# A change to a kernel

A Trainium2 kernel in raw Bass. Each change is traced through the code before it is run; then its result is given, and at the end why.

## The inputs

From the reference program:

~~~python
D_MODEL = 1024
BATCH = 1
SEQ = 512
DEPTH = 1
CTX_LEN = 256
GRID_W = 64
D_MIX = D_MODEL
HEAD_DIM = 64
ATT_HEADS = 8
ATT_KV_HEADS = 2
GQA_GROUP = ATT_HEADS // ATT_KV_HEADS
D_ATT = ATT_HEADS * HEAD_DIM
D_ATT_KV = ATT_KV_HEADS * HEAD_DIM
ATT_SCALE = HEAD_DIM ** -0.5
ROPE_THETA = 10000.0
ROPE_PAIRS = HEAD_DIM // 4
Q_BLOCK = 128
RWKV_HEADS = 8
RWKV_HEAD = 64
D_RWKV = RWKV_HEADS * RWKV_HEAD
D_DECAY_LORA = 64
D_AAA_LORA = 64
D_GATE_LORA = 128
D_RWKV_IN = 3 * D_RWKV + D_DECAY_LORA + D_AAA_LORA + D_GATE_LORA
D_IN = D_ATT + 2 * D_ATT_KV + D_RWKV_IN
ATT_CUTS = (D_ATT, D_ATT + D_ATT_KV, D_ATT + 2 * D_ATT_KV)
RWKV_CUTS = (D_RWKV, 2 * D_RWKV, 3 * D_RWKV, 3 * D_RWKV + D_DECAY_LORA,
             3 * D_RWKV + D_DECAY_LORA + D_AAA_LORA)
N_EXPERTS = 16
CAPACITY_FACTOR = 2
D_EXPERT = D_MODEL
N_MOD = 6
LN_EPS = 1e-5
RMS_EPS = 1e-6
GN_EPS = 64e-5
L2_EPS = 1e-12
ALPHA = (2.0 * DEPTH) ** 0.25
BETA = (8.0 * DEPTH) ** -0.25
DEPTH_2 = 2
N_HEADS_DIL = 6
def setup_inputs(seed=0):
    out = dict(first_inputs(seed))
    for name, value in second_inputs(seed + 1).items():
        if name != "x":
            out[name + "_2"] = value
    return out
def setup_inputs(seed=0):
    import zlib
    import numpy as np
    out = dict(_drawn_inputs(seed))
    spreads = {}
    factors = {'q_gain': 8.0,
     'k_gain': 8.0,
     'decay_up': 8.0,
     'lnx_g': 4.031,
     'lnx_b': 8.0,
     'diff_subln_gain_2': 4.851}
    for name, (base, spread) in spreads.items():
        noise = np.random.default_rng([zlib.crc32(name.encode()), seed]).standard_normal(out[name].shape)
        drawn = base * np.exp(spread * noise) if base else spread * noise
        out[name] = __import__('jax').numpy.asarray(drawn.astype(out[name].dtype))
    for name, factor in factors.items():
        out[name] = (out[name] * factor).astype(out[name].dtype)
    return out
~~~

## The kernel

This version passes the check below. Parts that the changes do not touch are left out, as marked.

~~~python
from contextlib import ExitStack
import math
import numpy as np
import concourse.bass as bass
from concourse import mybir
F32 = mybir.dt.float32
F32R = mybir.dt.float32r
ALU = mybir.AluOpType
ACT = mybir.ActivationFunctionType
AX = mybir.AxisListType
P = 128
D = 1024
KD = D // P
T, TC = 512, 256
NT, NTC = T // P, TC // P
NTA = NT + NTC
NALL = T + TC
HD = 64
# ... lines 19 to 22 left out
NF = FF // P
# ... lines 24 to 26 left out
SLOT = 4096
RING = 4
NEG = -1.0e30
# ... lines 30 to 35 left out
    mid = 63
# ... lines 37 to 53 left out
    ones2 = np.kron(np.eye(2), np.ones((64, 64))).astype(np.float32)
# ... lines 55 to 62 left out
    mult = np.zeros(rel.shape)
    for w, dil in ((128, 1), (512, 4), (2048, 16)):
# ... lines 65 to 67 left out
    dil = np.stack([np.where(mult > 0, -a * rel + lnm, NEG) for a in sl(6)]).astype(np.float32)
    dif = np.stack([np.where(rel >= 0, -a * rel, NEG) for a in sl(4)]).astype(np.float32)
    bias = np.concatenate([dil, dif])
# ... lines 71 to 78 left out
    def past(self, *key):
        lane, n = self.known.get(key, ("pe", 0))
        assert not self.final or key in self.known, key
        return self.sems[lane], n
class Lane:
    def __init__(self, name, engine, sem, marks):
        self.name, self.engine, self.sem, self.marks = name, engine, sem, marks
        self.wait_ge = engine.wait_ge
        self.n = 0
    def did(self, ins, *key):
        self.n += 1
        if key:
            self.marks.now[key] = (self.name, self.n)
    def name_last(self, *key):
        self.marks.now[key] = (self.name, self.n)
    def own(self):
        return self.sem, self.n
def build(nc, a, out, known, final, upto, debug):
    ctx = ExitStack()
    marks = Marks(known, final)
    with ctx:
# ... lines 100 to 105 left out
        arena = ctx.enter_context(nc.sbuf_tensor("arena", [P, ARENA - RING_WORDS], F32))
# ... lines 107 to 115 left out
        banks = ctx.enter_context(nc.psum_tensor("banks", [P, 8, 512], F32))
# ... lines 117 to 122 left out
        def region(off, *shape):
            n = int(np.prod(shape))
            if off < RING_WORDS:
                assert off + n <= RING_WORDS, (off, shape)
                return shaped(ring[:, off:off + n], shape)
            assert off + n <= ARENA, (off, shape)
            return shaped(arena[:, off - RING_WORDS:off - RING_WORDS + n], shape)
# ... lines 130 to 150 left out
        past = marks.past
        V, S, TE, G = nc.vector, nc.scalar, nc.tensor, nc.gpsimd
        views = {"final_x": None}
        def program(l_):
# ... lines 155 to 188 left out
            def small(key, pairs, after=None, when=()):
                smalls[key] = (small_in[len(smalls)], 16 * len(pairs))
                if me.name == "sp":
                    for k in when:
                        me.wait_ge(*past(*k))
                    if after:
                        for e in ("pe", "act", "dve", "pool"):
                            me.wait_ge(*past("end", after, e))
                    for dst, src in pairs:
                        me.engine.dma_start(dst, src).then_inc(smalls[key][0], 16)
            def stage(name, fence=True, **fns):
                if me.name == "sp":
                    stages.append(name)
                    return
                fn = fns.get(me.name)
                if fn is not None:
                    if stages and fence:
                        for other in ("pe", "act", "dve", "pool"):
                            me.wait_ge(*past("end", stages[-1], other))
                    fn(me)
                me.name_last("end", name, me.name)
                stages.append(name)
            def split(l, name, v, unit, depth):
                x_, lo, hi, n = unit
                if l is act:
                    if n is not None:
                        l.wait_ge(ring_full[n[0] % RING], n[1])
                    if v >= depth:
                        l.wait_ge(*past(name, "used", v - depth))
                    l.did(S.activation(hi, x_, ACT.Copy).then_inc(l.sem, 1), name, "hi", v)
                else:
                    l.wait_ge(*past(name, "hi", v))
                    l.did(V.tensor_tensor(lo, x_, hi, ALU.subtract).then_inc(l.sem, 1), name, "lo", v)
# ... lines 222 to 226 left out
            def products(name, groups, act_extra=None, dve_extra=None, pool_fn=None, units=(), depth=2, fence=True, before=None, presplit=0, begun=None):
# ... lines 228 to 231 left out
                def f_pe(l):
                    for i, g in enumerate(groups):
                        if i >= 8:
                            l.wait_ge(*past(name, "read", i - 8))
                        if begun and i == 0:
                            for t in (2, 3):
                                l.wait_ge(*past(begun[1], "lo", t))
                        for n in g.get("loads", ()):
                            l.wait_ge(ring_full[n[0] % RING], n[1])
                        for k in g.get("have", ()):
                            l.wait_ge(*smalls[k])
                        for key in g.get("after", ()):
                            l.wait_ge(*past(*key))
                        if "unit" in g:
                            l.wait_ge(*past(name, "lo", g["unit"]))
                        bank = banks[:, i % 8, :]
                        ms = g["mms"]
                        for j, m in enumerate(ms):
                            if begun and i < begun[0]:
                                ins = TE.matmul(m[1](bank)[:, T // 2:T], m[2], m[3][:, T // 2:T], start=m[4], stop=m[5])
                            elif m[0] == "t":
                                ins = TE.transpose(m[1](bank), m[2], m[3])
                            else:
                                ins = TE.matmul(m[1](bank), m[2], m[3], start=m[4], stop=m[5])
                        l.did(ins.then_inc(l.sem, 1), name, "made", i)
                        if "name" in g:
                            l.name_last(*g["name"])
                        if "unit" in g:
# ... lines 260 to 265 stand in the diff
                        if before:
                            before(l)
                        for i, g in enumerate(groups):
# ... lines 269 to 271 left out
                            if g.get("first", (None,))[0] == who:
                                l.wait_ge(*past(name, "made", i))
# ... lines 274 to 422 left out
                    l.did(ins.then_inc(l.sem, 1), self.name, "rows", i)
# ... lines 424 to 572 left out
            def shift(l, j):
# ... lines 574 to 580 left out
                for t0, t1, o in ((0, T, 1), (T, NALL, 3)):
                    l.did(V.scalar_tensor_tensor(out=sft[:, j, t0:t1], in0=p[:, t0 + o:t1 + o], scalar=omu[:, j:j + 1],
# ... lines 583 to 589 stand in the diff
                sbs, pt, st = bufs
# ... lines 591 to 593 left out
                nset = 2 if lam is not None else 1
                full = width(0) == width(NT - 1)
# ... lines 596 to 607 left out
                by_cnt = {c: kg for kg, (_, c) in tb_of.items()}
                def sc_view(u, s, w):
# ... lines 610 to 642 stand in the diff
                                l.wait_ge(*past(name, "T", *by_cnt[c - 3]))
                            for m, (v, j) in enumerate(tiles(k)[4 * g:4 * g + 4]):
                                ins = TE.transpose(banks[:, b, m * P:(m + 1) * P], sb(2 * k + v)[:, j * P:(j + 1) * P], ident)
                            l.did(ins.then_inc(l.sem, 1), name, "turned", k, g)
                    def values(k):
# ... lines 648 to 653 stand in the diff
                            for v in range(2):
                                h = pairs[p][v]
                                po = HD * (h % 2)
# ... lines 657 to 684 stand in the diff
                        l.did(V.reciprocal(c[:, 4:4 + nset], c[:, 2:2 + nset]).then_inc(l.sem, 1), name, "R", u)
                        if nset == 2:
                            l.wait_ge(*l.own())
                            l.did(V.tensor_tensor(c[:, 5:6], c[:, 5:6], lam, ALU.mult).then_inc(l.sem, 1))
# ... lines 689 to 696 left out
                                                         op0=ALU.mult, op1=ALU.add).then_inc(l.sem, 1), name, "P", u)
                        else:
                            l.did(V.tensor_scalar(p1, p1, c[:, 4:5], None, ALU.mult).then_inc(l.sem, 1), name, "P", u)
# ... lines 700 to 711 left out
                                        l.wait_ge(*past(name, "turned", (u - NB) // 2, groups((u - NB) // 2)[-1]))
# ... lines 713 to 715 left out
                    for u in range(2 * N + lag):
                        if u < 2 * N:
# ... lines 718 to 722 left out
                                l.wait_ge(*past(name, "turned", k, groups(k)[-1]))
# ... lines 724 to 726 left out
                                                             op0=ALU.mult, op1=ALU.add).then_inc(l.sem, 1), name, "biased", u)
                            else:
                                v = sb(u).rearrange("p (s n) -> p s n", s=2)[:, :, 0:w]
                                l.did(V.scalar_tensor_tensor(out=v, in0=banks[:, sbank(u, 0):sbank(u, 0) + 2, 0:w], scalar=scale,
                                                             in1=bias(h, t).unsqueeze(1).to_broadcast([P, 2, w]),
                                                             op0=ALU.mult, op1=ALU.add).then_inc(l.sem, 1), name, "biased", u)
                        if u >= lag:
                            finish(u - lag)
                        if u < 2 * N:
                            l.wait_ge(*past(name, "biased", u))
# ... lines 737 to 742 stand in the diff
                        l.wait_ge(*past(name, "max", u))
                        c = cs(u)
                        for s in range(nset):
# ... lines 746 to 749 left out
                    def normal(u):
                        p1 = sb(u)[:, 0:width(units[u][1])]
                        l.wait_ge(*past(name, "R", u))
                        l.did(S.activation(p1, p1, ACT.Copy, scale=cs(u)[:, 4:5]).then_inc(l.sem, 1), name, "N", u)
                    def evac(k):
                        for g in groups(k):
# ... lines 756 to 772 stand in the diff
                                normal(2 * k - 1)
# ... lines 774 to 796 stand in the diff
                sbs = [m2.take(NALL) for _ in range(4)]
# ... lines 798 to 888 left out
                def score(h, t):
                    g = h // (NH // NKV)
                    p, hs = [h in pair for pair in PAIRED].index(True), slice(64 * g, 64 * g + 64)
                    q = qT[hs, p, t * P:(t + 1) * P]
                    return [[(q, kT[hs, 0:512], 0, 512), (q, kT[hs, 512:768], 512, 256)]]
# ... lines 894 to 903 left out
            def part_three():
# ... lines 905 to 982 left out
                def keys_pool(l):
# ... lines 984 to 992 left out
                    for j in range(4):
# ... lines 994 to 1000 stand in the diff
                    for j in range(4):
# ... lines 1002 to 1088 left out
                        l.did(ins.then_inc(l.sem, 1), ro, "squares", j)
# ... lines 1090 to 1094 left out
                        l.did(ins.then_inc(l.sem, 1), ro, "turned", t)
# ... lines 1096 to 1332 left out
                            l.did(ins.then_inc(l.sem, 1), co, "turned", d)
# ... lines 1334 to 1736 left out
                            l.did(ins.then_inc(l.sem, 1), wt, "made", t, hf)
# ... lines 1738 to 1748 left out
                            l.did(ins.then_inc(l.sem, 1), wt, "turned", t, hf)
# ... lines 1750 to 1807 left out
                              .then_inc(l.sem, 1), wt, "mixT", t)
# ... lines 1809 to 2018 left out
                            l.did(ins.then_inc(l.sem, 1), ex, "turned", q, hf)
# ... lines 2020 to 2194 left out
            def part_five():
# ... lines 2196 to 2256 left out
                        l.did(ins.then_inc(l.sem, 1), name, "turned", t, hf)
# ... lines 2258 to 2323 left out
                                                      ALU.subtract).then_inc(l.sem, 1), name, "lo", t)
# ... lines 2325 to 2346 left out
                    def f_pe(l):
                        if last:
                            return
                        for t in range(2 if done else 0, NT):
                            if t == NT - 1:
                                first_half(l, ahead[0], ahead[2], name)
                            turn_x(l, name, t)
# ... lines 2354 to 2356 left out
                        l.did(G.tensor_tensor(lo, w_, hi, ALU.subtract).then_inc(l.sem, 1), nxt, "lo", 0)
# ... lines 2358 to 2365 left out
                    def f_pe(l):
                        l.wait_ge(*smalls["open"])
                        l.wait_ge(*past(ex, "read_up", q))
                        l.did(TE.transpose(banks[:, 3, 0:98], grows[0:98, :], ident[0:98, 0:98]).then_inc(l.sem, 1), name, "gains")
                        for t in range(NT):
                            if t == 1:
                                l.wait_ge(*past(name, "gcols"))
                            if t >= 2:
                                l.wait_ge(*past(ex, "added", q, 2 * t + 1))
                            if t == NT - 1:
                                first_half(l, nxt, w_groups, name)
                            turn_x(l, name, t)
# ... lines 2378 to 2448 left out
                                                      ALU.subtract).then_inc(l.sem, 1), name, "lo", t)
# ... lines 2450 to 2470 left out
                        l.did(V.tensor_tensor(w_lo, w_, w_hi, ALU.subtract).then_inc(l.sem, 1), nxt, "lo", 0)
# ... lines 2472 to 2588 left out
                        l.did(V.tensor_tensor(dparts[d][1], diff[d], dparts[d][0], ALU.subtract).then_inc(l.sem, 1), sx, "lo", d)
# ... lines 2590 to 2630 left out
                        l.did(V.tensor_tensor(lo, x_, hi, ALU.subtract).then_inc(l.sem, 1), sx, "lo", v, name)
# ... lines 2632 to 2732 left out
                                l.did(ins.then_inc(l.sem, 1), sx, "P", p, v)
# ... lines 2734 to 2830 left out
                        def tile(u, t):
                            _, w_lo, w_hi, n = w_units[u]
                            for c in range(2):
                                f, ts = 2 * u + c, slice(t * P, (t + 1) * P)
                                for hf in range(2):
                                    ns = slice(hf * 512, (hf + 1) * 512)
                                    h_hi, h_lo = h_his[u][:, c, ts], hid_lo[:, f, ts]
                                    bank = banks[:, 2 * t + hf, :]
                                    TE.matmul(bank, h_hi, w_hi[:, c, ns], start=(f == 0), stop=False)
                                    TE.matmul(bank, h_hi, w_lo[:, c, ns], start=False, stop=False)
                                    ins = TE.matmul(bank, h_lo, w_hi[:, c, ns], start=False, stop=(f == NF - 1))
                            return ins
# ... lines 2843 to 2869 left out
                def mixer(l_, early, behind):
# ... lines 2871 to 2899 left out
                    for c0 in sorted(list(fm) + list(tm)):
# ... lines 2901 to 2916 left out
                        else:
                            width, v0 = tm[c0]
                            wide = max(width, 256)
                            for t in range(NT):
                                ts = slice(t * P, (t + 1) * P)
                                gs.append({"by": halves(len(gs)), "loads": [n], "unit": u,
                                           "read": copy_out(vt[:, t, v0:v0 + width], lambda b, width=width: b[:, 0:width]),
                                           "mms": three(lambda b, wide=wide: b[:, 0:wide],
                                                        [((hT_hi[:, k, ts], hT_lo[:, k, ts]), (hi[:, k, :], lo[:, k, :]))
                                                         for k in range(KD)])})
# ... lines 2927 to 2956 stand in the diff
                    wt = region(hT_at + 1536, 2, 1280)
                    after3, after2 = region(extra + 2560, 2, P), region(extra + 2560 + 2 * P, 2, 2 * P)
                    nb = nm + "stick"
                    where = {0: (0, 0, 0), 1: (1, 0, 512), 3: (1, 384, 896), 2: (2, 0, 1024)}
                    flat = lambda i: banks[:, 3 * (i % 2):3 * (i % 2) + 3, :].rearrange("p a b -> p (a b)")[:, 0:1280]
                    wo_src = a["w_out_2"][l_].rearrange("(k p) n -> p k n", p=P)
                    wos = [stream(wo_src[:, 4 * s_:4 * s_ + 4, :], (4, D)) for s_ in range(2)]
                    mix_hi, mix_lo = h_r(hT_at, KD, T), mix_r(mixT_at, KD, T)
                    on = nm + "out"
                    w_units, m_units = [], []
                    for u in range(KD // 2):
                        n = wos[u // 2][0]
                        at_ = (n[0] % RING) * SLOT + (u % 2) * 2 * D
# ... lines 2970 to 2985 stand in the diff
                            later = {3: [], 2: [(1, from_(3, 1))], 1: [(1, from_(2, 1)), (2, after3[:, i % 2, :])],
                                     0: [(1, from_(1, 1)), (2, after2[:, i % 2, :])]}
                            for s_ in (0, 1, 3, 2):
                                b, c, _ = where[s_]
# ... lines 2990 to 2997 left out
                            l.did(ins.then_inc(l.sem, 1), nb, "zc", i)
                        def values(h):
                            po = half(h)
                            l.wait_ge(*past(nb, "w", h))
                            if h >= 2:
                                l.wait_ge(*past(nb, "o", h - 2))
                            else:
                                l.wait_ge(*past(nb, "sub_var"))
                            for j in range(NT):
                                oj = where[j][2]
# ... lines 3008 to 3033 stand in the diff
                                l.wait_ge(*l.own())
                                l.did(S.activation(rs2, rs2, ACT.Exp, scale=-0.5).then_inc(l.sem, 1), nb, "sub_sd")
                            if i >= 1:
                                h = i - 1
                                l.wait_ge(*past(nb, "clamped", h))
                                l.did(S.activation(wt[:, h % 2, :], wt[:, h % 2, :], ACT.Exp).then_inc(l.sem, 1), nb, "exp", h)
                                if h:
# ... lines 3041 to 3048 stand in the diff
                        po = half(h)
                        l.did(S.activation(mixT[po:po + HD, 5 + h // 2, :], banks[po:po + HD, 6 + h % 2, :], ACT.Copy).then_inc(l.sem, 1), nb, "o", h)
                    def st_dve(l):
                        def mask(buf):
# ... lines 3053 to 3070 stand in the diff
                                l.did(V.tensor_tensor(two[:, 0:P], v[:, 640:768], v[:, 1024:1152], ALU.add).then_inc(l.sem, 1))
# ... lines 3072 to 3080 stand in the diff
                            if i >= 1:
                                h = i - 1
                                l.wait_ge(*past(nb, "zc", h))
                                if h >= 2:
                                    l.wait_ge(*past(nb, "pv", h - 2))
                                l.did(V.tensor_scalar(wt[:, h % 2, :], flat(h), 0.0, None, ALU.min).then_inc(l.sem, 1), nb, "clamped", h)
# ... lines 3087 to 3113 stand in the diff
                        l.name_last(on, "turned")
                        for u in (2, 3):
                            l.wait_ge(*past(on, "lo", u))
                        for t in range(NT):
                            if t == NT - 1:
                                turn_x(l, behind, 0)
                            tile(2, t)
                            if t == NT - 1:
# ... lines 3122 to 3128 stand in the diff
                opening(next(part))
                for l_ in range(2):
# ... lines 3131 to 3207 left out
~~~

## The check

Each version is built for the chip and then run in the instruction-level simulator with its race detector on. The run must end, and the outputs must be finite and agree with the reference within bounds. A version can fail by a data race, a semaphore race, a deadlock, NaN or inf, wrong values, a read of memory that it has not written, or a refusal by the build. The simulator fills memory that was never written with NaN and refuses most reads of bytes that still belong to an earlier tile. The race detector takes semaphore waits and drains, with what follows from them, as order. Queue order serves between TensorE's matmuls and transposes, except in the row-tile case below; on another engine it does not order a compute instruction's write after an earlier compute instruction's read, whatever the distance. It also counts as data races, when nothing orders them, two engines on one PSUM bank and 32-partition quadrant, reads included; two matmuls from different row tiles of one tiling mode into one bank and quadrant; and two Pool instructions in which different Q7 cores both read or both write the same 16 partitions, the cores being counted from each operand's start partition. A wait on an engine's compute instruction covers its earlier compute instructions. Most reads of SBUF or PSUM bytes last written under another tensor's name are refused, padding included.

## Change 1, to the kernel above

~~~diff
--- before.py
+++ after.py
@@ -260,6 +260,8 @@
                             l.name_last(name, "used", g["unit"])
                         for n in g.get("loads", ()):
                             l.name_last("freed", n[0])
+                        if "behind" in g:
+                            g["behind"](l)
                 def reader(who):
                     def f(l):
                         done = [presplit]
@@ -583,7 +585,8 @@
                                                  in1=tt[:, t0:t1], op0=ALU.mult, op1=ALU.add).then_inc(l.sem, 1), "shifted", j)
             products("w_in", groups, units=units, before=split_h)
             pass
-            def attention(name, pairs, width, score, val, dst, scale, bufs, bias=None, lam=None, need=(), mid=None, pool_fn=None):
+            def attention(name, pairs, width, score, val, dst, scale, bufs, bias=None, lam=None, need=(), mid=None, pool_fn=None,
+                          prior=None, ahead_of=None):
                 steps = [(p, t) for p in range(len(pairs)) for t in range(NT)]
                 N = len(steps)
                 units = [(pairs[p][e], t) for p, t in steps for e in range(2)]
@@ -610,33 +613,44 @@
                     if w > 512:
                         return banks[:, sbank(u, 0):sbank(u, 0) + 2, :].rearrange("p a b -> p (a b)")[:, 0:w]
                     return banks[:, sbank(u, s), 0:w]
-                def f_pe(l):
+                ahead = 4 if nset == 1 and not full else 2
+                def scores(l, k, which=(0, 1)):
+                    def free(u):
+                        if u >= ahead:
+                            l.wait_ge(*past(name, "max" if bias is not None else "E", u - ahead))
+                        elif prior:
+                            prior["bank"](l, u)
+                    if nset == 1:
+                        for v in range(2):
+                            free(2 * k + v)
+                    both = [[(sc_view(u, s, width(units[u][1]))[:, c:c + n], q, kk)
+                             for s, pieces in enumerate(score(*units[u])) for q, kk, c, n in pieces]
+                            for u in (2 * k, 2 * k + 1)]
+                    if nset == 2:
+                        order = [(v, m) for v in which for m in range(2)]
+                    else:
+                        order = [(v, m) for m in range(len(both[0])) for v in range(2)]
+                    for v, m in order:
+                        o, q, kk = both[v][m]
+                        if nset == 2 and m == 0:
+                            free(2 * k + v)
+                        ins = TE.matmul(o, q, kk, start=True, stop=True)
+                        if m == len(both[v]) - 1:
+                            l.did(ins.then_inc(l.sem, 1), name, "S", 2 * k + v)
+                def first_scores(l):
                     for k in need:
                         l.wait_ge(*smalls[k])
-                    def scores(k, which=(0, 1)):
-                        def free(u):
-                            if u >= ahead:
-                                l.wait_ge(*past(name, "max" if bias is not None else "E", u - ahead))
-                        if nset == 1:
-                            for v in range(2):
-                                free(2 * k + v)
-                        both = [[(sc_view(u, s, width(units[u][1]))[:, c:c + n], q, kk)
-                                 for s, pieces in enumerate(score(*units[u])) for q, kk, c, n in pieces]
-                                for u in (2 * k, 2 * k + 1)]
-                        if nset == 2:
-                            order = [(v, m) for v in which for m in range(2)]
-                        else:
-                            order = [(v, m) for m in range(len(both[0])) for v in range(2)]
-                        for v, m in order:
-                            o, q, kk = both[v][m]
-                            if nset == 2 and m == 0:
-                                free(2 * k + v)
-                            ins = TE.matmul(o, q, kk, start=True, stop=True)
-                            if m == len(both[v]) - 1:
-                                l.did(ins.then_inc(l.sem, 1), name, "S", 2 * k + v)
+                    scores(l, 0)
+                    if ahead == 4:
+                        scores(l, 1)
+                def f_pe(l):
+                    if not prior:
+                        first_scores(l)
                     def turn(k):
                         for v in range(2):
                             l.wait_ge(*past(name, "P", 2 * k + v))
+                        if prior and k == 0:
+                            prior["turn"](l)
                         for g in groups(k):
                             b, c = tb_of[k, g]
                             if c >= 3:
@@ -648,6 +662,8 @@
                         p, t = steps[k]
                         if t == 0 and p:
                             l.wait_ge(*past(name, "out", p - 1))
+                        elif t == 0 and prior:
+                            prior["values"](l)
                         for g in groups(k):
                             l.wait_ge(*past(name, "T", k, g))
                         for j in range(n_key[t]):
@@ -657,28 +673,28 @@
                                 ins = TE.matmul(banks[po:po + HD, 7, t * P:(t + 1) * P], val(h, j), pt[:, k % 2, v * n_key[t] + j, :],
                                                 start=(j == 0), stop=(j == n_key[t] - 1))
                         l.did(ins.then_inc(l.sem, 1), name, "pv", k)
-                    ahead = 4 if nset == 1 and not full else 2
-                    scores(0)
-                    if ahead == 4:
-                        scores(1)
                     for k in range(N + 2):
                         if nset == 2:
                             if 1 <= k < N:
-                                scores(k, (1,))
+                                scores(l, k, (1,))
                             if k + 1 < N:
-                                scores(k + 1, (0,))
+                                scores(l, k + 1, (0,))
                         elif ahead == 4:
                             if 1 <= k < N - 1:
-                                scores(k + 1)
+                                scores(l, k + 1)
                         elif 1 <= k < N:
-                            scores(k)
+                            scores(l, k)
                         if bias is None and 1 <= k <= N:
                             turn(k - 1)
                         if k >= 2:
                             values(k - 2)
+                        if k == N and ahead_of:
+                            ahead_of(l)
                         if bias is not None and 1 <= k <= N:
                             turn(k - 1)
                 def f_dve(l):
+                    if prior:
+                        prior["dve"](l)
                     def inverse(u):
                         l.wait_ge(*past(name, "E", u))
                         c = cs(u)
@@ -737,6 +753,12 @@
                             l.did(V.reduce_max(cs(u)[:, 0:nset], v, axis=AX.X, negate=True).then_inc(l.sem, 1), name, "max", u)
                         if 1 <= u <= 2 * N:
                             inverse(u - 1)
+                def out_(l, k):
+                    p, t = steps[k]
+                    if t == NT - 1:
+                        l.wait_ge(*past(name, "pv", k))
+                        for to, rows in dst(pairs[p]):
+                            l.did(S.activation(to, banks[rows, 7, :], ACT.Copy).then_inc(l.sem, 1), name, "out", p)
                 def f_act(l):
                     def weights(u):
                         w = width(units[u][1])
@@ -756,17 +778,15 @@
                             l.wait_ge(*past(name, "turned", k, g))
                             if k >= 2:
                                 l.wait_ge(*past(name, "pv", k - 2))
+                            elif prior:
+                                prior["evac"](l, k)
                             m = len(tiles(k)[4 * g:4 * g + 4])
                             l.did(S.activation(pt[:, k % 2, 4 * g:4 * g + m, :].rearrange("p a b -> p (a b)"),
                                                banks[:, tb_of[k, g][0], 0:m * P], ACT.Copy).then_inc(l.sem, 1), name, "T", k, g)
-                    def out_(k):
-                        p, t = steps[k]
-                        if t == NT - 1:
-                            l.wait_ge(*past(name, "pv", k))
-                            for to, rows in dst(pairs[p]):
-                                l.did(S.activation(to, banks[rows, 7, :], ACT.Copy).then_inc(l.sem, 1), name, "out", p)
                     if nset == 2:
                         for k in range(N + 3):
+                            if k == N + 1 and ahead_of:
+                                ahead_of(l)
                             if k < N:
                                 weights(2 * k)
                             if 1 <= k <= N:
@@ -774,23 +794,28 @@
                             if 2 <= k <= N + 1:
                                 evac(k - 2)
                             if k >= 3:
-                                out_(k - 3)
+                                out_(l, k - 3)
                             if k < N:
                                 weights(2 * k + 1)
                                 normal(2 * k)
+                            if k == 0 and prior:
+                                prior["act"](l)
                         return
                     for k in range(N + 2):
                         for v in range(2):
                             u = 2 * k + v
                             if mid is not None and u == 4:
                                 mid(l)
+                            if prior and u == 2:
+                                prior["act"](l)
                             if u < 2 * N:
                                 weights(u)
-                        if k >= 2:
-                            out_(k - 2)
+                        if k >= 2 and not (ahead_of and k == N + 1):
+                            out_(l, k - 2)
                         if 1 <= k <= N:
                             evac(k - 1)
-                stage(name, pe=f_pe, act=f_act, dve=f_dve, pool=pool_fn)
+                yield first_scores, lambda l: out_(l, N - 1)
+                stage(name, fence=prior is None, pe=f_pe, act=f_act, dve=f_dve, pool=pool_fn)
             def part_two():
                 hole = Stack(base.at, base.at + KD * NALL)
                 m2 = after_proj.branch()
@@ -994,7 +1019,8 @@
                         l.did(G.tensor_scalar(rkx[:, j, :], rkx[:, j, :], cols[:, 22 + j:23 + j], None, ALU.mult).then_inc(l.sem, 1), "rkx")
                     l.wait_ge(*past("gate_tanh"))
                     l.did(G.tensor_scalar(sft[:, 13, 0:T], sft[:, 13, 0:T], 0.5, 0.5, ALU.mult, ALU.add).then_inc(l.sem, 1), "gate")
-                views["attend"](lora_act, keys_pool)
+                for _ in views["attend"](lora_act, keys_pool):
+                    pass
                 def in_pe(l, n, d):
                     nm = f"rk{n}"
                     TE.matmul(banks[:, 2, :], sft[0:64, 12, tok(n, d)], up[0:64, d, :], start=True, stop=True)
@@ -2927,30 +2953,19 @@
                     yield nm, units[0], gs[0:2]
                     b_dil = [region(y_at_ + i * T, T) for i in range(4)] + [gt1[:, 0:T], gt1[:, T:D]]
                     small(nm + "bias", [(b_dil[i], a["k_bias"][i, :, 0:T]) for i in range(6)], after=f"mid{l_}a")
-                    products(nm, gs, units=units, fence=False, presplit=1, begun=(2, early))
                     pt = region(base.at + 4 * D, 2, 2 * NT, P)
                     b_dif = region(rest_end, 4, T)
-                    small(nm + "bias2", [(b_dif, a["k_bias"][6:10, :, 0:T].rearrange("h p n -> p h n"))], after=nm)
                     width = lambda t: P * (t + 1)
                     half = lambda h: HD * (h % 2)
                     rows_of = lambda h: slice(half(h), half(h) + HD)
                     def s_dil(h, t):
                         return [[(qk[rows_of(h), h // 2, t * P:(t + 1) * P], qk[rows_of(h), 3 + h // 2, 0:width(t)], 0, width(t))]]
-                    attention(nm + "dil", ((0, 1), (2, 3), (4, 5)), width, s_dil, lambda h, j: vt[:, j, h * HD:(h + 1) * HD],
-                              lambda pair: [(mixT[:, pair[0] // 2, :], slice(0, P))], HD ** -0.5,
-                              ([region(extra + i * T, T) for i in range(6)], pt, stats[:, 64:112].rearrange("p (a b) -> p a b", b=8)),
-                              bias=lambda h, t: b_dil[h][:, 384 - P * t:T], need=(nm + "bias",))
                     def s_dif(h, t):
                         out_ = []
                         for e in range(2):
                             hs = slice(half(h) + 32 * e, half(h) + 32 * e + 32)
                             out_.append([(qk[hs, 6 + h // 2, t * P:(t + 1) * P], qk[hs, 8 + h // 2, 0:width(t)], 0, width(t))])
                         return out_
-                    attention(nm + "dif", ((0, 1), (2, 3)), width, s_dif, lambda h, j: vt[:, j, 384 + h * HD:384 + (h + 1) * HD],
-                              lambda pair: [(mixT[:, 3 + pair[0] // 2, :], slice(0, P))], 32 ** -0.5,
-                              ([region(extra + i * D, D) for i in range(3)] + [region(y_at_ + i * D, D) for i in range(2)] + [region(hT_at + 2048, D)],
-                               pt, stats[:, 64:112].rearrange("p (a b) -> p a b", b=8)),
-                              bias=lambda h, t: b_dif[:, h, 384 - P * t:T], lam=lam[:, 4 + l_:5 + l_], need=(nm + "bias2",))
                     sq2 = region(y_at_, 2, T)
                     rs2 = region(y_at_ + 2 * T, 2, T)
                     sp = region(extra, 2, 1280)
@@ -2970,16 +2985,71 @@
                         w_units.append((region(at_, 2, D), ring_r(at_, 2, D), ffn_r(ytmp_at + ((1 - u) * 2 * D if u < 2 else 13312 + (u - 2) * 2 * D), 2, D), n))
                         ks = slice(2 * u, 2 * u + 2)
                         m_units.append((mixT[:, ks, :], mix_lo[:, ks, :], mix_hi[:, ks, :], None))
+                    def z(l, i):
+                        if i >= 2:
+                            l.wait_ge(*past(nb, "clamped", i - 2))
+                        elif i:
+                            l.wait_ge(*past(nm + "dif", "T", 7, 1))
+                        else:
+                            l.wait_ge(*past(nm + "dif", "max", 15))
+                        for s_ in (0, 1, 3, 2):
+                            b, c, _ = where[s_]
+                            n = T - s_ * P
+                            ins = TE.matmul(banks[:, 3 * (i % 2) + b, c:c + n], qk[rows_of(i), 13 + i // 2, s_ * P:(s_ + 1) * P],
+                                            qk[rows_of(i), 10 + i // 2, s_ * P:T], start=(s_ != 3), stop=True, skip_group_check=(s_ == 3))
+                        l.did(ins.then_inc(l.sem, 1), nb, "z", i)
+                    def softplus(l, i):
+                        l.wait_ge(*past(nb, "z", i))
+                        if i >= 2:
+                            l.wait_ge(*past(nb, "zc", i - 2))
+                        else:
+                            l.wait_ge(*past(nm + "dif", "turned", 6 + i, 1))
+                        l.did(S.activation(sp[:, i % 2, :], flat(i), ACT.Softplus).then_inc(l.sem, 1), nb, "ln", i)
+                    def stick_begin(l):
+                        if l is act:
+                            softplus(l, 0)
+                        else:
+                            z(l, 0)
+                    def last_value_rows(l):
+                        l.wait_ge(*past(nm, "made", 31))
+                        gs[31]["read"](l, banks[:, 7, :])
+                        l.name_last(nm, "read", 31)
+                    def first_dil(l, u):
+                        l.wait_ge(*past(nm, "read", 24 + u))
+                    def turn_dil(l):
+                        for i in (28, 29, 30):
+                            l.wait_ge(*past(nm, "read", i))
+                    di, df = nm + "dil", nm + "dif"
+                    dif = attention(df, ((0, 1), (2, 3)), width, s_dif, lambda h, j: vt[:, j, 384 + h * HD:384 + (h + 1) * HD],
+                                    lambda pair: [(mixT[:, 3 + pair[0] // 2, :], slice(0, P))], 32 ** -0.5,
+                                    ([region(extra + i * D, D) for i in range(3)] + [region(y_at_ + i * D, D) for i in range(2)] + [region(hT_at + 2048, D)],
+                                     pt, stats[:, 64:112].rearrange("p (a b) -> p a b", b=8)),
+                                    bias=lambda h, t: b_dif[:, h, 384 - P * t:T], lam=lam[:, 4 + l_:5 + l_], need=(nm + "bias2",),
+                                    ahead_of=stick_begin,
+                                    prior={"bank": lambda l, u: l.wait_ge(*past(di, "max", 21 + 2 * u)),
+                                           "turn": lambda l: l.wait_ge(*past(di, "T", 11, 1)),
+                                           "values": lambda l: l.wait_ge(*past(di, "out", 2)),
+                                           "dve": lambda l: l.wait_ge(*past(di, "biased", 23)),
+                                           "evac": lambda l, k: l.wait_ge(*past(di, "pv", 10 + k)),
+                                           "act": lambda l: dil_last(l)})
+                    dif_scores, _ = next(dif)
+                    sb_at = ws[4][0][0] % RING * SLOT
+                    dil = attention(di, ((0, 1), (2, 3), (4, 5)), width, s_dil, lambda h, j: vt[:, j, h * HD:(h + 1) * HD],
+                                    lambda pair: [(mixT[:, pair[0] // 2, :], slice(0, P))], HD ** -0.5,
+                                    ([region(sb_at + i * T, T) for i in range(6)], pt, stats[:, 64:112].rearrange("p (a b) -> p a b", b=8)),
+                                    bias=lambda h, t: b_dil[h][:, 384 - P * t:T], need=(nm + "bias",), ahead_of=dif_scores,
+                                    prior={"bank": first_dil, "turn": turn_dil,
+                                           "values": lambda l: l.wait_ge(*past(nm, "read", 31)),
+                                           "dve": lambda l: None, "evac": lambda l, k: None, "act": last_value_rows})
+                    dil_scores, dil_last = next(dil)
+                    gs[28]["behind"] = dil_scores
+                    gs[30]["by"], gs[31]["by"] = "act", None
+                    products(nm, gs, units=units, fence=False, presplit=1, begun=(2, early))
+                    small(nm + "bias2", [(b_dif, a["k_bias"][6:10, :, 0:T].rearrange("h p n -> p h n"))], after=nm)
+                    next(dil, None)
+                    slot_user[ws[4][0][0] % RING] = (di, "turned", 11, 1)
+                    next(dif, None)
                     def st_pe(l):
-                        def z(i):
-                            if i >= 2:
-                                l.wait_ge(*past(nb, "clamped", i - 2))
-                            for s_ in (0, 1, 3, 2):
-                                b, c, _ = where[s_]
-                                n = T - s_ * P
-                                ins = TE.matmul(banks[:, 3 * (i % 2) + b, c:c + n], qk[rows_of(i), 13 + i // 2, s_ * P:(s_ + 1) * P],
-                                                qk[rows_of(i), 10 + i // 2, s_ * P:T], start=(s_ != 3), stop=True, skip_group_check=(s_ == 3))
-                            l.did(ins.then_inc(l.sem, 1), nb, "z", i)
                         def after_sums(i):
                             l.wait_ge(*past(nb, "sp", i))
                             from_ = lambda j, m: sp[:, i % 2, where[j][2]:where[j][2] + m * P]
@@ -3008,26 +3078,28 @@
                                 ins = TE.matmul(banks[po:po + HD, 6 + h % 2, j * P:T], vt[:, j, 640 + h * HD:640 + (h + 1) * HD],
                                                 wt[:, h % 2, oj:oj + T - j * P], start=(j == 0), stop=(j == NT - 1))
                             l.did(ins.then_inc(l.sem, 1), nb, "pv", h)
-                        z(0)
-                        l.wait_ge(*past(nb, "squares"))
-                        for k in range(2):
-                            ins = TE.matmul(banks[:, 6 + k, :], ones2, sq2[:, k, :], start=True, stop=True)
-                        l.did(ins.then_inc(l.sem, 1), nb, "sub_sums")
-                        z(1)
+                        z(l, 1)
                         for i in range(6):
                             after_sums(i)
                             if i:
                                 values(i - 1)
+                            else:
+                                l.wait_ge(*past(nb, "squares"))
+                                for k in range(2):
+                                    ins = TE.matmul(banks[:, 6 + k, :], ones2, sq2[:, k, :], start=True, stop=True)
+                                l.did(ins.then_inc(l.sem, 1), nb, "sub_sums")
                             if i + 2 < 6:
-                                z(i + 2)
+                                z(l, i + 2)
+                        l.wait_ge(*past(on, "lo", 0))
+                        l.wait_ge(*past(nb, "clamped", 4))
+                        tile(0, 0)
+                        l.wait_ge(*past(nb, "clamped", 5))
+                        tile(0, 1)
                         values(5)
                     def st_act(l):
                         for i in range(7):
-                            if i < 6:
-                                l.wait_ge(*past(nb, "z", i))
-                                if i >= 2:
-                                    l.wait_ge(*past(nb, "zc", i - 2))
-                                l.did(S.activation(sp[:, i % 2, :], flat(i), ACT.Softplus).then_inc(l.sem, 1), nb, "ln", i)
+                            if 0 < i < 6:
+                                softplus(l, i)
                             if i == 2:
                                 l.wait_ge(*past(nb, "sub_var"))
                                 l.did(S.activation(rs2, sq2, ACT.Ln).then_inc(l.sem, 1))
@@ -3041,8 +3113,11 @@
                                     l.wait_ge(*past(nb, "pv", h - 1))
                                     out_copy(l, h - 1)
                             if i == 4:
+                                split(l, on + "m", 0, m_units[0], KD)
                                 split(l, on, 0, w_units[0], KD)
-                                split(l, on + "m", 0, m_units[0], KD)
+                        l.wait_ge(*past(nb, "scaled"))
+                        split(l, on + "m", 1, m_units[1], KD)
+                        split(l, on, 1, w_units[1], KD)
                         l.wait_ge(*past(nb, "pv", 5))
                         out_copy(l, 5)
                     def out_copy(l, h):
@@ -3053,18 +3128,19 @@
                             for v in (buf[:, 0:1024].rearrange("p (a n) -> p a n", a=2)[:, :, 0:P],
                                       buf[:, 896:1152].rearrange("p (a n) -> p a n", a=2)):
                                 l.did(V.tensor_tensor(v, v, sbk[:, 2, :].unsqueeze(1).to_broadcast([P, 2, P]), ALU.mult).then_inc(l.sem, 1))
-                        l.did(V.tensor_tensor(sq2, mixT[:, 3:5, :], mixT[:, 3:5, :], ALU.mult).then_inc(l.sem, 1), nb, "squares")
                         for i in range(7):
                             if i == 4:
                                 l.wait_ge(*past(nb, "sub_sd"))
                                 l.did(V.scalar_tensor_tensor(out=mixT[:, 3:5, :], in0=mixT[:, 3:5, :], scalar=gcols[:, 96 + l_:97 + l_],
-                                                             in1=rs2, op0=ALU.mult, op1=ALU.mult).then_inc(l.sem, 1))
+                                                             in1=rs2, op0=ALU.mult, op1=ALU.mult).then_inc(l.sem, 1), nb, "scaled")
                             if i < 6:
                                 l.wait_ge(*past(nb, "ln", i))
                                 mask(sp[:, i % 2, :])
                                 l.name_last(nb, "sp", i)
                                 if i >= 2:
                                     l.wait_ge(*past(nb, "zc", i - 2))
+                                else:
+                                    l.wait_ge(*past(df, "turned", 7, 1))
                                 l.wait_ge(*l.own())
                                 two, v = after2[:, i % 2, :], sp[:, i % 2, :]
                                 l.did(V.tensor_tensor(after3[:, i % 2, :], v[:, 1152:1280], v[:, 896:1024], ALU.add).then_inc(l.sem, 1))
@@ -3072,9 +3148,12 @@
                                 l.wait_ge(*l.own())
                                 l.did(V.tensor_tensor(two[:, P:2 * P], v[:, 768:896], after3[:, i % 2, :], ALU.add).then_inc(l.sem, 1), nb, "sums", i)
                             if i == 5:
+                                split(l, on + "m", 0, m_units[0], KD)
                                 split(l, on, 0, w_units[0], KD)
-                                split(l, on + "m", 0, m_units[0], KD)
                             if i == 0:
+                                l.wait_ge(*past(df, "out", 1))
+                                l.did(V.tensor_tensor(sq2, mixT[:, 3:5, :], mixT[:, 3:5, :], ALU.mult).then_inc(l.sem, 1), nb, "squares")
+                            if i == 1:
                                 l.wait_ge(*past(nb, "sub_sums"))
                                 l.did(V.tensor_scalar(sq2, banks[:, 6:8, :], 1.0 / HD, NORM_EPS, ALU.mult, ALU.add).then_inc(l.sem, 1),
                                       nb, "sub_var")
@@ -3087,27 +3166,33 @@
                                 l.wait_ge(*past(nb, "exp", h))
                                 mask(wt[:, h % 2, :])
                                 l.name_last(nb, "w", h)
-                    stage(nb, pe=st_pe, act=st_act, dve=st_dve)
+                        split(l, on + "m", 1, m_units[1], KD)
+                        split(l, on, 1, w_units[1], KD)
                     gain_rows(nm + "g", (l_, 3), (l_, 4), nm + "stick")
                     def split_out(l):
-                        for u in range(1, KD // 2):
+                        l.wait_ge(*past(nb, "o", 5))
+                        for u in range(2, KD // 2):
                             split(l, on + "m", u, m_units[u], KD)
                             split(l, on, u, w_units[u], KD)
+                    def tile(u, t):
+                        _, w_lo, w_hi, n = w_units[u]
+                        ts = slice(t * P, (t + 1) * P)
+                        for k in (2 * u, 2 * u + 1):
+                            for hf in range(2):
+                                ns = slice(hf * 512, (hf + 1) * 512)
+                                bank = banks[:, 2 * t + hf, :]
+                                TE.matmul(bank, mix_hi[:, k, ts], w_hi[:, k % 2, ns], start=(k == 0), stop=False)
+                                TE.matmul(bank, mix_hi[:, k, ts], w_lo[:, k % 2, ns], start=False, stop=False)
+                                ins = TE.matmul(bank, mix_lo[:, k, ts], w_hi[:, k % 2, ns], start=False, stop=(k == KD - 1))
+                        return ins
+                    stage(nb, fence=False, pe=st_pe, act=st_act, dve=st_dve)
                     def out_pe(l):
-                        def tile(u, t):
-                            _, w_lo, w_hi, n = w_units[u]
-                            ts = slice(t * P, (t + 1) * P)
-                            for k in (2 * u, 2 * u + 1):
-                                for hf in range(2):
-                                    ns = slice(hf * 512, (hf + 1) * 512)
-                                    bank = banks[:, 2 * t + hf, :]
-                                    TE.matmul(bank, mix_hi[:, k, ts], w_hi[:, k % 2, ns], start=(k == 0), stop=False)
-                                    TE.matmul(bank, mix_hi[:, k, ts], w_lo[:, k % 2, ns], start=False, stop=False)
-                                    ins = TE.matmul(bank, mix_lo[:, k, ts], w_hi[:, k % 2, ns], start=False, stop=(k == KD - 1))
-                            return ins
                         for u in range(2):
                             l.wait_ge(*past(on, "lo", u))
-                            for t in range(NT):
+                            for t in range(0 if u else 2, NT):
+                                if u == 0 and t == 3:
+                                    for h in (4, 5):
+                                        l.wait_ge(*past(nb, "o", h))
                                 ins = tile(u, t)
                             l.did(ins.then_inc(l.sem, 1), on, "used", u)
                         l.name_last("freed", w_units[1][3][0])
@@ -3122,7 +3207,7 @@
                                 turn_x(l, behind, 1)
                             l.did(tile(3, t).then_inc(l.sem, 1), on, "done", t)
                         l.name_last("freed", w_units[3][3][0])
-                    stage(on, pe=out_pe, act=split_out, dve=split_out)
+                    stage(on, fence=False, pe=out_pe, act=split_out, dve=split_out)
                     if l_ == 0:
                         views["mix0"] = mixT
                 part = ffn(0, 0, "open", "mid0a", hooks={("dve", 4): lam_sums, ("act", 6): lam_exp, ("dve", 8): lam_difference})
~~~

### Trace

1. Hunks in order.
 - `products`: a group may carry `"behind"`, called on the PE lane after its marks.
 - `attention`: becomes a generator with `prior` and `ahead_of`; `scores`, `first_scores` and `out_` are lifted out; the fence is dropped when `prior` is given; an `ahead_of` call is added on PE at `k == N` and on ACT at `k == N + 1`.
 - part three: iterates over `views["attend"]`.
 - mixer: dil, dif and stick are chained without fences. Dil's score buffers move to ring slot `ws[4]`; groups 28, 30 and 31 are altered; `wos` is streamed before `products`.
 - stick: `z` and `softplus` are lifted; sub_sums and squares move later; `tile(0,0)` and `tile(0,1)` run before `values(5)`; unit 1 is split inside stick; split order is swapped; `on` is unfenced.

2. w_in to dil, PSUM. Group i uses bank `i % 8`, so 24..31 fill banks 0..7. Dil has nset 1 and varying width, so `ahead = 4`. The `sbank` body is left out; four single-bank units before reuse fit banks 0..3. `first_dil` waits `read 24+u` for u = 0..3, freeing those banks. `scores(l,0)` frees both units before any matmul. `turn_dil` waits reads 28, 29, 30 (banks 4..6) and values waits read 31 (bank 7). The banks close.

3. Does every group still get read? `gs[30]["by"] = "act"` and `gs[31]["by"] = None` leave group 31 to `last_value_rows`, which waits `made 31`, copies bank 7 and names `read 31`. ACT reaches it at u == 2, after weights(0) and weights(1). Those need only dil max 0 and 1, which follow the scores behind group 28. PE's group 31 waits read 23, already done. PE `turn(0)` needs P 0 and P 1, and `values(0)` needs read 31. No cycle. Other `vt` writers are covered by reads 28..30. The reader's own body is left out.

4. Dil buffers in the ring. Six T-wide buffers are 3072 words of a 4096-word slot. With 32 groups and 512-column slots (8·512 = 4096 words), ws has six entries, so the `wos` streams take the slots of ws[2] and ws[3]. Slot ws[4] is next loaded after those two streams, under `slot_user[...] = (di, "turned", 11, 1)`. That call precedes any later stream. The first DVE write follows dil S 0, which follows group 28 on PE; matmuls complete in program order, so ws[4] reads are over. Key (11,1) exists: k = 11 has t = 3, eight tiles, groups 0 and 1.

5. Dil to dif. At PE k = 12, after `values(10)`, `dif_scores` waits max 21 and 23. Dif units 0 and 1 take two banks each, and dil units 20..23 held those four. Dil S 22 and 23 were issued at k = 10. DVE reaches max 23 without `turn(11)`, since biased 23 needs only turned 8. No deadlock. bias2 is issued by `small` before `next(dil, None)`, so `smalls` has the key.

6. Does dif overwrite live dil data? Dif buffers 3 and 4 lie at `y_at_`, over `b_dil`. `prior["dve"]` waits biased 23, the last read of the biases. Buffers 0..2 at `extra` no longer meet dil's. The `pt` halves wait pv 10 and pv 11, matching k % 2. Transpose banks wait T 11,1. Bank 7 waits `out 2`, made by `dil_last` on ACT at dif k = 0. That waits pv 11, which needs T 11 from dil's own last evac and P 22/23 from DVE. ACT's earlier normal(0) needs R 0, hence dif S 0 and S 1, issued already. Closed. Shared `cs` columns: DVE has waited E of each dil unit through `inverse` before dif's max rewrites that column, and ACT writes sums only after dif max.

7. Dif to stick. At PE k = 8, `z(l,0)` writes banks 0..2 after max 15. `z(l,1)` writes banks 3..5 after T 7,1. ACT `softplus(0)` writes extra..+1280, which is buffer 0 and 256 words of buffer 1: units 12 and 13, read by step 6; it waits `turned 6,1`. `softplus(1)` reaches +2560, buffers 1 and 2, and waits `turned 7,1`. DVE's `after3`/`after2` writes and `sq2` (buffer 3, unit 15) follow `past(df, "turned", 7, 1)`. All match.
 ACT order at k = 9: softplus(0) before evac(7). z 0 precedes turn(7) on PE and needs T 6, which evac(6) gave at k = 8. No cycle.

8. Sub-norm. Squares waits `past(df, "out", 1)`, so `mixT[:, 3:5]` is written and bank 7 drained. Bank 6 was drained by T 7,1. PE i = 0: after_sums(0), squares, sub_sums, z(2) on clamped 0. DVE i = 1: ln 1, sub_sums, sub_var, then clamped 0 on zc 0, already done. ACT i = 1 does softplus(1); i = 2 does softplus(2), then sub_var. Values(0) and values(1) wait sub_var before writing banks 6 and 7. Suspicion: does the scaling race the squares read? It waits sub_sd, which follows sub_var on DVE. Closed.

9. Early output tiles. `tile(0,0)` writes banks 0,1 after clamped 4; `tile(0,1)` writes 2,3 after clamped 5 (stick 5 holds 3..5). `on lo 0` must cover the mixT halves: both ACT and DVE now split `on + "m"` first, so it does. Later t = 2 uses banks 4,5, free since clamped 5; t = 3 uses 6,7 and waits o 4 and o 5. Flags: k = 0 starts each bank and `range(0 if u else 2, NT)` repeats none. Values(5) writes bank 7, apart from the open groups.

10. Unit 1 split in stick. If `h_r` is word-sized, `mix_hi` chunks 2,3 cover hT_at+1024..2048, overlapping `wt[:,0]` from +1536. Is head 4 done? ACT at i = 6 has waited pv 4, the last read of wt[0]; head 5 uses wt[1] from +2816. Chunk 3 is scaled data, and ACT waits `scaled`, which also ends the reads of `rs2` should `ytmp_at` coincide with `y_at_`. DVE waits each hi. Units 2 and 3 overlap wt[1]; ACT waits pv 5 and DVE waits o 5, which follows it. Closed.

11. Builder matters. `tile` is bound before `stage(nb, ...)` runs. `gain_rows` moved ahead of the stage, but its `small` waits end marks from `known`, so program order is immaterial. Whether `views["attend"]` returns the generator is left out; it is unchanged, so a plain returned call is enough.

12. Each removed fence is matched by an explicit wait. The riskiest access is `softplus(0)` writing over dif's score buffers while step 7 is still unturned; `past(nm + "dif", "turned", 6 + i, 1)` closes it. Next is mix_hi over wt[0], closed by pv 4. Residual risk sits in unprinted lines: `sbank`, the ring order and the memory offsets. The forecast is a pass.

Verdict before the run: it passes the check (chance of passing: 81 in 100).

### Result

The version passed the check.

## Why change 1 passed

A near version failed with a data race:

~~~text
RaceCondition: Single-core race (core 0)
READ(arena) without proper synchronization with prior op WRITE(arena) which is Activation instruction #1047, but this READ is only synchronized with Activation instructions through #1046.
Prior Instruction I-25771 : ACT Activation wait:S[pe_results]>=995 out=[dt.float32@arena_set+3840:[[36824, 64], [1, 512]]] in=[dt.float32@banks_set+3072:[[4096, 64], [1, 512]], 0, 1, 0] func=ActivationFunctionType.Copy  update:S[act_results]++1
[cut]
~~~

From that version to this one:

~~~diff
--- before.py
+++ after.py
@@ -3171,4 +3171,5 @@
                     gain_rows(nm + "g", (l_, 3), (l_, 4), nm + "stick")
                     def split_out(l):
+                        l.wait_ge(*past(nb, "o", 5))
                         for u in range(2, KD // 2):
                             split(l, on + "m", u, m_units[u], KD)
~~~

The weakest place is the reread of `mixT` after the stick heads. `out_copy` writes it on ACT, and `split_out` on ACT then reads it as `x_`. The old `stage(on, ...)` was fenced: its loop over `("pe", "act", "dve", "pool")` made ACT wait for its own end mark. `fence=False` removes that, and `l.wait_ge(*past(nb, "o", 5))` replaces it.

The near version lacks only this line. Its message names an ACT copy of 64 partitions from partition 0, input `banks_set+3072`, which is 3072 / 512 = bank 6. That matches `out_copy(l, 4)` writing `mixT[0:64, 7, :]`, first read by unit 3. Waiting for `pv` 5 covers `exp` 5, because `pv` 5 needs `w` 5. `exp` 5 sits just before `out_copy(l, 4)` on ACT, which fits #1046 and #1047.

The reader is not named. It is likely ACT's own `split`, since DVE waits for ACT's `hi`, issued after both copies. One wait on `o` 5 covers both copies.

The deciding rule is in the check's text and the message: between compute instructions outside TensorE, semaphore waits and drains, with what follows from them, give order, queue order does not. The Trainium skill's VectorE page measured stale same-engine reads without a semaphore, including a ScalarE accumulator used as the next `scale`; this ScalarE copy followed by a tensor read was not run on a chip.

The trace in hindsight. The forecast was right. Steps 2 to 9 pair the removed fences with waits and recount correctly. Step 10 reaches the deciding line but uses it only for the overlap with `wt[1]`: "ACT waits pv 5 and DVE waits o 5, which follows it". It never asks whether ACT may reread what ACT wrote in `out_copy`, the risk the near run exposes. Step 12 names `softplus(0)` as riskiest instead. Steps 2, 4, 10 and 11 leaned on left-out lines: `sbank`, the number of streams, the size of `h_r` and the return of `views["attend"]`. The pass shows no fault from them in the simulator.

To carry over. When a stage fence that also waited on the engine's own end mark is removed, list what each non-TensorE engine rereads from its own earlier writes, and find a semaphore wait covering the last of those writes, not just an instruction before it.
